# A change to a kernel

A Trainium2 kernel in raw Bass. Each change is traced through the code before it is run; then its result is given, and at the end why.

## The inputs

From the reference program:

~~~python
D_MODEL = 1024
BATCH = 1
SEQ = 256
DEPTH = 2
HEAD_DIM = 64
MIX_WIDTH = D_MODEL
DIFF_WIDTH = MIX_WIDTH // 2
DIFF_HEADS = DIFF_WIDTH // (2 * HEAD_DIM)
SWA_WIDTH = MIX_WIDTH - DIFF_WIDTH
SWA_Q_HEADS = SWA_WIDTH // HEAD_DIM
SWA_KV_HEADS = 2
SWA_GROUP = SWA_Q_HEADS // SWA_KV_HEADS
WINDOW = 128
BLOCK = 128
D_FF = ((8 * D_MODEL // 3 + 127) // 128) * 128
ROPE_THETA = 10000.0
ALPHA = (2.0 * DEPTH) ** 0.25
BETA = (8.0 * DEPTH) ** -0.25
LN_EPS = 1e-5
RMS_EPS = 1e-5
DQ = DIFF_HEADS * 2 * HEAD_DIM
DK = DIFF_HEADS * 2 * HEAD_DIM
DV = DIFF_HEADS * 2 * HEAD_DIM
SQ = SWA_Q_HEADS * HEAD_DIM
SK = SWA_KV_HEADS * HEAD_DIM
SV = SWA_KV_HEADS * HEAD_DIM
IN_COLS = DQ + DK + DV + SQ + SK + SV
CHUNK = 64
D_A = D_MODEL // 2
S5_H = 16
S5_G = D_A // S5_H
S5_P = 64
DT_MIN = 1e-3
DT_MAX = 1e-1
D_B = D_MODEL - D_A
POOL_WINDOWS = (2, 4, 8, 16)
POOL_GROUPS = len(POOL_WINDOWS)
POOL_C = D_B // POOL_GROUPS
SB_HEADS = 16
SB_HEAD_DIM = D_MODEL // SB_HEADS
TOP_K = 2
def setup_inputs(seed=0):
    out = dict(first_inputs(seed))
    for name, value in second_inputs(seed + 1).items():
        if name != "x":
            out[name + "_2"] = value
    return out
def setup_inputs(seed=0):
    import zlib
    import numpy as np
    out = dict(_drawn_inputs(seed))
    spreads = {}
    factors = {'swa_sink': 8.0,
     's5_lambda_re_2': 8.0,
     's5_b_im_2': 2.894,
     's5_c_re_2': 2.69,
     's5_c_im_2': 3.368,
     'ln_ffn_g_2': 3.963}
    for name, (base, spread) in spreads.items():
        noise = np.random.default_rng([zlib.crc32(name.encode()), seed]).standard_normal(out[name].shape)
        drawn = base * np.exp(spread * noise) if base else spread * noise
        out[name] = jnp.asarray(drawn.astype(out[name].dtype))
    for name, factor in factors.items():
        out[name] = (out[name] * factor).astype(out[name].dtype)
    return out
~~~

## The kernel

This version passes the check below. Parts that the changes do not touch are left out, as marked.

~~~python
import math
from contextlib import ExitStack, contextmanager
import numpy as np
import concourse.bass as bass
from concourse import mybir
ALU = mybir.AluOpType
ACT = mybir.ActivationFunctionType
F32 = mybir.dt.float32
F32R = mybir.dt.float32r
I32 = mybir.dt.int32
AX_X = mybir.AxisListType.X
P = 128
T = 256
TT = T // P
D = 1024
KD = D // P
DEPTH = 2
# ... lines 18 to 27 left out
HD = 64
# ... lines 29 to 33 left out
N_EXPERTS = 16
D_EXPERT = 512
EXPERT_STEPS = D_EXPERT // HALF
# ... lines 37 to 41 left out
S5_TILES = G5 * P5 // P
POOL_WINDOWS = (2, 4, 8, 16)
SLOTS = P
# ... lines 45 to 49 left out
TP_MID = float(np.float32(TWO_PI - TP_HI) * 1.0)
TP_MID = math.floor((TWO_PI - TP_HI) * 2.0 ** 21) / 2.0 ** 21
# ... lines 52 to 58 stand in the diff
    def __call__(self, sem, k=1):
# ... lines 60 to 66 left out
        before = dict(self.n)
# ... lines 68 to 81 left out
class FeedForward(Gated):
# ... lines 83 to 86 left out
    def gate_up(self, i, j, u):
        at = 2 * i + j
# ... lines 89 to 92 left out
    def down(self, i, j):
        at = 2 * i + j
# ... lines 95 to 99 left out
        ins = [w.rearrange("e (u k p) (j c) -> u j e p k c", p=P, u=2, c=HALF) for w in (w1, w3)]
# ... lines 101 to 103 left out
        e, half = i + j // EXPERT_STEPS, j % EXPERT_STEPS
# ... lines 105 to 111 left out
def program(nc, a, out):
    with ExitStack() as ctx:
# ... lines 114 to 117 left out
        def sem(name):
            return ctx.enter_context(nc.semaphore(name))
# ... lines 120 to 123 left out
        xt_hi = sb("xt_hi", [P, KD, T], F32R)
        xt_lo = sb("xt_lo", [P, KD, T], F32R)
# ... lines 126 to 135 left out
        cst = sb("cst", [P, C_END])
# ... lines 137 to 142 left out
        pool_w = sb("pool_w", [P, 4, P])
        rw_hi = sb("rw_hi", [P, KD, N_EXPERTS], F32R)
        rw_lo = sb("rw_lo", [P, KD, N_EXPERTS], F32R)
        before = sb("before", [P, N_EXPERTS, N_EXPERTS])
        half_pi = sb("half_pi", [P, 1])
        position = sb("position", [P, TT], I32)
        work = nc.alloc_sbuf_tensor_at("work", [P, 14336], F32, offset=WORK_AT)
        slot_mem = nc.alloc_sbuf_tensor_at("slot_mem", [P, 11744], F32R, offset=WORK_AT)
        overflow = sb("overflow", [P, 1], I32)
        y_bank = [[bank(f"y{t}{c}") for c in range(2)] for t in range(TT)]
        h_bank = [bank(f"h{t}") for t in range(TT)]
        turn_bank = [bank(f"turn{t}") for t in range(TT)]
# ... lines 155 to 158 left out
        const_loaded = sem("const_loaded")
        const_made = sem("const_made")
        gb_loaded = sem("gb_loaded")
        x_loaded = sem("x_loaded")
        first_half = sem("first_half")
# ... lines 164 to 173 left out
        xt_hi_ready = sem("xt_hi_ready")
        xt_lo_ready = sem("xt_lo_ready")
        tile_taken = sem("tile_taken")
        dve_link = sem("dve_link")
        act_link = sem("act_link")
        pool_link = sem("pool_link")
# ... lines 180 to 183 left out
        lam_sums = sem("lam_sums")
        lam_exps = sem("lam_exps")
        row_ready = sem("row_ready")
# ... lines 187 to 203 left out
        s5_loaded = sem("s5_loaded")
# ... lines 205 to 207 left out
        wide_turned = sem("wide_turned")
        wide_copied = sem("wide_copied")
        turns_ready = sem("turns_ready")
        trig_ready = sem("trig_ready")
        bu_ready = sem("bu_ready")
        scan_ready = sem("scan_ready")
# ... lines 214 to 219 stand in the diff
        routed = sem("routed")
# ... lines 221 to 227 left out
        all_half = [sem(f"all_half{l}") for l in range(DEPTH)]
        slots_ready = [sem(f"slots_ready{l}") for l in range(DEPTH)]
        gathered = [sem(f"gathered{l}") for l in range(DEPTH)]
        xe_ready = [sem(f"xe_ready{l}") for l in range(DEPTH)]
        first_gates = [sem(f"first_gates{l}") for l in range(DEPTH)]
        turn_taken = [sem(f"turn_taken{l}") for l in range(DEPTH)]
        last_out = [sem(f"last_out{l}") for l in range(DEPTH)]
        ye_hi_ready = [sem(f"ye_hi_ready{l}") for l in range(DEPTH)]
        ye_lo_ready = [sem(f"ye_lo_ready{l}") for l in range(DEPTH)]
        block = ctx.enter_context(nc.Block())
        ff = [[FeedForward(a["ffn1_w_in"][l], a["ffn1_w_out"][l]), FeedForward(a["ffn2_w_in"][l], a["ffn2_w_out"][l])]
# ... lines 239 to 243 left out
        def _(sp):
            seen = Tally(sp)
            n = [0]
            def load(*pieces):
                s = n[0] % RAW
                if n[0] >= RAW:
                    sp.wait_ge(lo_ready, seen(lo_ready))
                k = pieces[0].shape[1]
                dst = raw[s][:, :].rearrange("p (k c) -> p k c", k=k)
                c = UNIT // k // len(pieces)
                for q, src in enumerate(pieces):
                    sp.dma_start(dst[:, :, q * c:(q + 1) * c], src).then_inc(unit_loaded[s], 32 // len(pieces))
                n[0] += 1
# ... lines 257 to 298 left out
        def carve(tensor, at, *dims):
            n = int(np.prod(dims))
            v = tensor[:, at:at + n]
            if len(dims) == 1:
                return v
            names = "abcd"[:len(dims)]
# ... lines 305 to 311 stand in the diff
        kt1 = carve(work, 7680, 6, T)
# ... lines 313 to 327 left out
        ab_row = carve(work, 2048, TT, D)
# ... lines 329 to 335 stand in the diff
        n5 = carve(work, 12288, 2, 2, T)
        st5 = carve(work, 13312, 2, 2, T)
        b_nat = carve(work, 8192, 2, 16, 16)
        bb_wide = carve(work, 8704, 2, 16, 32)
# ... lines 340 to 346 stand in the diff
        sub_g = carve(params, 512, DEPTH, P)
        sink = carve(params, 768, DEPTH, SWA_Q)
        router_w = carve(params, 784, KD, N_EXPERTS)
        router_b = carve(params, 912, N_EXPERTS)
        lam_re, lam_im, log_dt = (carve(params, 928 + 16 * i, S5_TILES) for i in range(3))
        pool_scale = carve(params, 976, 4)
        d_skip = carve(params, 980, 4)
        N_LOADS = 14
        lam = carve(small, 0, DEPTH)
        lam_e = carve(small, 2, DEPTH, 2)
# ... lines 357 to 390 left out
        def _(pool):
            seen = Tally(pool)
            def link(ins):
                ins.then_inc(pool_link, 1)
                pool.wait_ge(pool_link, seen(pool_link))
            def load(dst, src, to=const_loaded):
                pool.dma_start(dst, src, allow_slow_non_contiguous=True).then_inc(to, 16)
# ... lines 398 to 444 left out
            for l in range(DEPTH):
# ... lines 446 to 453 left out
                if l == DEPTH - 1:
# ... lines 455 to 457 left out
                    pool.affine_select(out=tri_ones[:, 0:P], in_=tri_ones[:, 0:P], compare_op=ALU.not_equal,
                                       fill=-ELSEWHERE, base=0, pattern=[[-1, P]], channel_multiplier=1)\
                        .then_inc(const_made, 1)
# ... lines 461 to 466 stand in the diff
                else:
                    next_ln(a["ln_mix_g_2"][0], a["ln_mix_b_2"][0])
            def load_p(l):
                load(h[:, :, :], a["p_2"][l, 0].rearrange("(t p) c -> p t c", p=P), p_loaded)
            load_p(0)
            for i in range(S5_TILES):
                q, b = i % 4, i % 2
                pool.wait_ge(scan_ready, seen(scan_ready))
# ... lines 475 to 499 stand in the diff
# ... lines 500 to 510 left out
        def _(pe):
# ... lines 512 to 520 left out
            def tile(banks, parts=2, half=None):
                for u in range(parts):
                    w = unit(KD // parts)
                    width = UNIT // (KD // parts)
                    for t in range(TT):
                        for k in range(KD // parts):
                            mm = mm3(pe, banks[t][:, 0:width], xt_part(u * (KD // parts) + k, t), (w[0][:, k], w[1][:, k]),
                                     u == 0 and k == 0, u == parts - 1 and k == KD // parts - 1)
                        if t == 0 and u == parts - 1 and half is not None:
                            mm.then_inc(half, 1)
                    mm.then_inc(unit_used, 1)
# ... lines 532 to 556 left out
            def gated(w, half=first_half):
                def step(j):
                    tile(h_bank, half=half)
                    if j > 0:
                        down(j == 1, False)
                    turn_h()
                for j in range(w.peeled + 1):
                    step(j)
                with seen.loop(w.rounds, [(lo_ready, 6), (h_ready, 2 * TT), (ht_lo_ready, 2)]):
                    step(w.peeled + 1)
                    step(w.peeled + 2)
                n[0] += 6 * (w.rounds - 1)
                down(False, True)
# ... lines 570 to 583 left out
            def turn_rows(get, pairs, b0=0):
                for r in range(pairs):
                    b = (b0 + r) % 2
                    if r >= 2:
                        pe.wait_ge(col_ready, seen(col_ready))
                    for m in range(2):
                        for t in range(TT):
                            mm = pe.transpose(turn_bank[b][:, m * T + t * P:m * T + (t + 1) * P], get(2 * r + m, t),
                                              ident[:, :])
                    mm.then_inc(row_turned, 1)
                pe.wait_ge(col_ready, seen(col_ready, min(2, pairs)))
# ... lines 595 to 646 left out
            def stick_breaking():
# ... lines 648 to 669 left out
                def pv(i):
                    pe.wait_ge(pt_ready, seen(pt_ready))
                    pair, t = i // 2, i % 2
                    for c in range(2):
                        head = 2 * pair + c
                        at = (pair % 2) * T + t * P
                        for k in range(t + 1):
                            mm = pe.matmul(banks[pair // 2][HD * c:HD * c + HD, at:at + P],
# ... lines 678 to 681 left out
                pe.wait_ge(zm_ready, seen(zm_ready, 2))
# ... lines 683 to 690 stand in the diff
                    if r >= 2:
                        pe.wait_ge(wide_copied, seen(wide_copied))
                    for c in range(4):
# ... lines 694 to 696 left out
                            block = c_wide[:, r % 2, c, :]
# ... lines 698 to 705 stand in the diff
                        pe.wait_ge(scan_ready, seen(scan_ready))
                    for ri in range(2):
                        mm = pe.matmul(h_bank[i % 2][:, ri * T:(ri + 1) * T], bb_t[32 * q:32 * q + 32, ri, c, :],
                                       ab_t[32 * q:32 * q + 32, c, :], start=True, stop=True)
                    mm.then_inc(bu_ready, 1)
                def outputs(i):
                    c, q = i // 4, i % 4
                    pe.wait_ge(st_ready, seen(st_ready, 2))
                    for ri in range(2):
# ... lines 715 to 738 stand in the diff
                for t in range(TT):
# ... lines 740 to 766 left out
            def gathered_experts(l):
                turn, into_h, z = turn_bank[0], h_bank[0], (h_bank[1], turn_bank[1])
                def gather(q, b, dst):
                    for part in range(2):
                        for m in range(2):
                            at = (2 * part + m) * SLOTS
# ... lines 773 to 878 left out
        def _(act):
            seen = Tally(act)
            n = [0]
            def link(ins):
                ins.then_inc(act_link, 1)
                act.wait_ge(act_link, seen(act_link))
            def split(times=1):
                for _ in range(times):
                    s, r = n[0] % SPLIT, n[0] % RAW
                    act.wait_ge(unit_loaded[r], seen(unit_loaded[r], 32))
                    if n[0] >= SPLIT:
                        act.wait_ge(unit_used, seen(unit_used))
                    act.activation(hi[s][:, :], raw[r][:, :], ACT.Copy).then_inc(hi_ready, 1)
# ... lines 892 to 898 stand in the diff
                    split(1 if j == 0 else 2)
                    act.wait_ge(half, seen(half))
                    silu(0)
                    act.wait_ge(unit_used, seen.ahead(unit_used, 2 if j == 0 else 1))
                    silu(1)
                    split()
                    act.wait_ge(h_turned, seen(h_turned))
                    act.activation(ht_hi[:, :, :].rearrange("p k t -> p (k t)"), turn_bank[0][:, :], ACT.Copy)\
# ... lines 907 to 912 stand in the diff
                n[0] += 6 * (w.rounds - 1)
                if w is not moe[-1]:
                    split()
            def turned_to_xt():
                for t in range(TT):
                    for b in range(2):
                        act.wait_ge(x_turned, seen(x_turned))
                        act.activation(xt_hi[:, 4 * b:4 * b + 4, t * P:(t + 1) * P],
                                       turn_bank[b][:, :].rearrange("p (k t) -> p k t", k=4), ACT.Copy)\
                            .then_inc(xt_hi_ready, 1)
            def turned_rows(dsts):
                for r, dst in enumerate(dsts):
                    act.wait_ge(row_turned, seen(row_turned))
                    src = turn_bank[r % 2][:, :].rearrange("p (m t) -> p m t", m=2)
                    if len(dst.shape) == 3:
                        ins = act.activation(dst, src, ACT.Copy)
                    else:
                        for c in range(2):
# ... lines 931 to 937 stand in the diff
                act.wait_ge(act_link, seen(act_link))
                act.activation(rope[:, 0], rot[:, 0, 0:TT * HD].rearrange("p (t d) -> p t d", t=TT), ACT.Sin,
                               bias=half_pi[:, 0:1], scale=-1.0).then_inc(sines, 1)
            def hybrid(l):
                split(9)
                turned_rows([qz1[:, 0:2], qz1[:, 2:4], kt1[:, 0:2], kt1[:, 2:4], qz1[:, 4:6], qz1[:, 6:8], kt1[:, 4:6]])
                def exps(i):
                    b = i % 2
                    act.wait_ge(neg_ready, seen(neg_ready))
                    for c in range(2):
                        src = h_bank[b][:, c * T:(c + 1) * T] if i < 8 else e1[:, b, c]
# ... lines 949 to 953 left out
                def copies(i):
                    act.wait_ge(prob_turned, seen(prob_turned))
                    width = T if i < 8 else 2 * T
                    act.activation(pt1[:, i % 2, 0:width], turn_bank[i % 2][:, 0:width], ACT.Copy).then_inc(pt_ready, 1)
# ... lines 958 to 972 left out
            def stick_breaking():
                for j in range(6):
                    split(2)
                    if 1 <= j <= 4:
                        dst = (qz2, kt2)[(j - 1) // 2]
# ... lines 978 to 980 left out
                def logs(i):
# ... lines 982 to 986 left out
                    act.activation(v, v, ACT.Ln, bias=1.0).then_inc(sp_ready, 1)
                def weights(i):
                    b, n_keys = i % 2, (i % 2 + 1) * P
                    act.wait_ge(arg_ready, seen(arg_ready))
                    act.activation(w2[:, b, :, 0:n_keys], zm[:, b, :, 0:n_keys], ACT.Exp).then_inc(w_ready, 1)
                def copies(i):
                    act.wait_ge(prob_turned, seen(prob_turned))
                    for c in range(2):
                        at = slice(c * T, c * T + (i % 2 + 1) * P)
# ... lines 996 to 1005 left out
                for b in range(4):
                    act.activation(xt_hi[:, 2 * b:2 * b + 2, :],
# ... lines 1008 to 1016 stand in the diff
                act.wait_ge(s5_dve, seen(s5_dve))
# ... lines 1018 to 1038 stand in the diff
                act.activation(g5, g5, ACT.Sigmoid, scale=GELU_C).then_inc(s5_act, 1)
                act.wait_ge(s5_dve, seen(s5_dve))
                act.activation(xt_hi[:, 0:4, :], y5, ACT.Copy).then_inc(xt_hi_ready, 1)
                split()
                wait_units()
                for b in range(2):
                    act.activation(g5[:, 2 * b:2 * b + 2, :], h_bank[b][:, :].rearrange("p (m t) -> p m t", m=2),
# ... lines 1046 to 1056 stand in the diff
                    act.activation(rw_hi[:, :, :], router_w, ACT.Copy).then_inc(rw_hi_ready, 1)
# ... lines 1058 to 1060 left out
                for t in range(TT):
                    act.activation(xr[:, 0, t], x[:, t, :], ACT.Copy).then_inc(x_high, 1)
# ... lines 1063 to 1082 left out
            def gathered_experts(l):
# ... lines 1084 to 1091 left out
                def step(e, s, prev=True, next_=True):
# ... lines 1093 to 1104 left out
                    act.activation(ht_hi[:, :, 0:SLOTS], turn_bank[0][:, 0:2 * SLOTS].rearrange("p (k c) -> p k c", k=2),
                                   ACT.Copy).then_inc(ht_hi_ready, 1)
# ... lines 1107 to 1126 left out
                if l < DEPTH - 1:
# ... lines 1128 to 1144 stand in the diff
                turned_to_xt()
                before_experts(l)
                experts(l)
                if l < DEPTH - 1:
                    turned_to_xt()
        @block.vector
        def _(dve):
            seen = Tally(dve)
            n = [0]
            def link(ins):
                ins.then_inc(dve_link, 1)
                dve.wait_ge(dve_link, seen(dve_link))
            def split(times=1):
                for _ in range(times):
                    s, r = n[0] % SPLIT, n[0] % RAW
                    dve.wait_ge(hi_ready, seen(hi_ready))
                    dve.tensor_tensor(lo[s][:, :], raw[r][:, :], hi[s][:, :].bitcast(F32), ALU.subtract)\
                        .then_inc(lo_ready, 1)
                    n[0] += 1
            def wait_units():
                dve.wait_ge(unit_used, n[0] - AHEAD)
            def low_h():
                dve.wait_ge(ht_hi_ready, seen(ht_hi_ready))
# ... lines 1168 to 1174 stand in the diff
                        dve.wait_ge(gate_ready, seen(gate_ready))
                        up = h_bank[t][:, HALF:2 * HALF]
                        if w.experts:
                            e = i + j // EXPERT_STEPS
                            g = gates[:, t, e:e + 1] if isinstance(e, int) else gates[:, t, bass.ds(e, 1)]
                            ins = dve.scalar_tensor_tensor(out=h[:, t], in0=up, scalar=g, in1=gate_act[:, t],
                                                           op0=ALU.mult, op1=ALU.mult)
                        else:
                            ins = dve.tensor_tensor(h[:, t], up, gate_act[:, t], ALU.mult)
                        ins.then_inc(h_ready, 1)
                    split()
# ... lines 1186 to 1191 stand in the diff
                n[0] += 6 * (w.rounds - 1)
                if w is not moe[-1]:
                    split()
            def norm(k, coef, done, split_ahead=AHEAD):
                for t in range(TT):
# ... lines 1197 to 1200 left out
                    for c in range(2):
                        v = x[:, t, c * 512:(c + 1) * 512]
                        dve.scalar_tensor_tensor(out=v, in0=v, scalar=coef, in1=y_bank[t][c][:, :],
                                                 op0=ALU.mult, op1=ALU.add).then_inc(dve_link, 1)
# ... lines 1205 to 1216 left out
            def low_xt():
                for t in range(TT):
                    for b in range(2):
                        dve.wait_ge(xt_hi_ready, seen(xt_hi_ready))
                        at = (slice(None), slice(4 * b, 4 * b + 4), slice(t * P, (t + 1) * P))
# ... lines 1222 to 1229 left out
            def make_tables():
                dve.wait_ge(const_loaded, 16 * N_LOADS)
                prod = rot[:, 0, 0:DEPTH * 2 * HD].rearrange("p (l i d) -> p l i d", l=DEPTH, i=2)
                for l in range(DEPTH):
                    v = lam_in[:, l].rearrange("p (i j) d -> p j i d", j=2)
                    link(dve.tensor_tensor(prod[:, l], v[:, 0], v[:, 1], ALU.mult))
                dve.tensor_reduce(lam_e, prod, AX_X, ALU.add).then_inc(lam_sums, 1)
                dve.wait_ge(lam_exps, 1)
                for l in range(DEPTH):
                    link(dve.tensor_tensor(lam[:, l:l + 1], lam_e[:, l, 0:1], lam_e[:, l, 1:2], ALU.subtract))
                    link(dve.tensor_scalar(lam[:, l:l + 1], lam[:, l:l + 1], lambda_init(l), None, ALU.add))
                    link(dve.tensor_scalar(sub_g[:, l], sub_g[:, l], 1.0 - lambda_init(l), None, ALU.mult))
                link(dve.tensor_scalar(neg_sink, sink, -1.0, None, ALU.mult))
                pos = small[:, 52:54]
                link(dve.tensor_copy(pos, position[:, :]))
                ang = rot[:, 1, 0:TT * 32].rearrange("p (t f) -> p t f", t=TT)
                whole = rot[:, 1, 64:64 + TT * 32].rearrange("p (t f) -> p t f", t=TT)
                red = rot[:, 1, 128:128 + TT * 32].rearrange("p (t f) -> p t f", t=TT)
                for t in range(TT):
                    link(dve.tensor_scalar(ang[:, t], freq, pos[:, t:t + 1], None, ALU.mult))
                link(reduce_angle(red, ang, whole))
                link(dve.tensor_copy(rope[:, 0, :, 0:32], red))
                dve.tensor_copy(rope[:, 0, :, 32:64], red).then_inc(angles, 1)
                dve.wait_ge(sines, 1)
                link(dve.tensor_scalar(rope[:, 1, :, 0:32], rope[:, 1, :, 0:32], -1.0, None, ALU.mult))
# ... lines 1255 to 1335 left out
            def stick_breaking():
# ... lines 1337 to 1356 left out
                def exponents(i):
                    b, n_keys = i % 2, (i % 2 + 1) * P
                    dve.wait_ge(sp_ready, seen(sp_ready))
                    if i >= 2:
                        dve.wait_ge(prob_turned, 16 * DEPTH + i - 1)
# ... lines 1362 to 1364 left out
                    for c in range(2):
                        dve.tensor_tensor_scan(w2[:, b, c, 0:n_keys][:, ::-1], before[:, 1, 0:1].broadcast_to([P, n_keys]),
                                               soft[:, b, c, 0:n_keys][:, ::-1], 0.0, ALU.mult, ALU.add).then_inc(dve_link, 1)
                    dve.wait_ge(dve_link, seen(dve_link, 2))
                    dve.tensor_tensor(z, z, w2[:, b, :, 0:n_keys], ALU.subtract).then_inc(arg_ready, 1)
# ... lines 1370 to 1374 left out
                for b in range(4):
                    dve.wait_ge(xt_hi_ready, seen(xt_hi_ready))
                    dve.tensor_tensor(xt_lo[:, 2 * b:2 * b + 2, :],
# ... lines 1378 to 1385 stand in the diff
                reduce_angle(r5, ang5, k5).then_inc(s5_dve, 1)
# ... lines 1387 to 1390 left out
                link(dve.tensor_tensor(den, den, tmpb, ALU.add))
# ... lines 1392 to 1395 left out
                link(dve.tensor_scalar(lbr, lbr, 1.0, None, ALU.subtract))
                for f, (u, v), op in ((fre, (lam_re, lam_im), ALU.add), (fim, (lam_im, lam_re), ALU.subtract)):
                    link(dve.tensor_tensor(tmpa, lbr, u, ALU.mult))
                    link(dve.tensor_tensor(tmpb, lbi, v, ALU.mult))
                    first, second = (tmpa, tmpb) if op is ALU.add else (tmpb, tmpa)
                    link(dve.tensor_tensor(f, first, second, op))
                    link(dve.tensor_tensor(f, f, den, ALU.mult))
                dve.wait_ge(s5_loaded, 16 * 4)
                link(dve.memset(bb_wide, 0.0))
                f_re = fre.rearrange("p (i o) -> p i o", o=1).broadcast_to([P, 16, 16])
                f_im = fim.rearrange("p (i o) -> p i o", o=1).broadcast_to([P, 16, 16])
                for ri in range(2):
                    link(dve.tensor_tensor(bb_tmp[:, 0], b_nat[:, ri], f_re, ALU.mult))
                    link(dve.tensor_tensor(bb_tmp[:, 1], b_nat[:, 1 - ri], f_im, ALU.mult))
                    for g in range(2):
                        r = slice(P5 * g, P5 * g + P5)
                        link(dve.tensor_tensor(bb_wide[r, ri, :, 16 * g:16 * g + 16], bb_tmp[r, 0], bb_tmp[r, 1],
                                               ALU.subtract if ri == 0 else ALU.add))
                    for g in range(2):
# ... lines 1415 to 1434 stand in the diff
                        if i > 0:
# ... lines 1436 to 1442 stand in the diff
                        dve.tensor_tensor(m5[:, 0, 1], m5[:, 0, 1], m5[:, 1, 0], ALU.subtract).then_inc(dve_link, 1)
                        dve.wait_ge(dve_link, seen(dve_link, 2))
                        if i >= 2:
                            dve.wait_ge(st_ready, 2 * (i - 1))
                        for ri in range(2):
                            ins = dve.tensor_tensor_scan(s5[:, i % 2, ri], mag5[:, i:i + 1].broadcast_to([P, T]),
                                                         m5[:, 0, ri], 0.0, ALU.mult, ALU.add)
                        ins.then_inc(scan_ready, 1)
                dve.wait_ge(y_part, S5_TILES)
# ... lines 1452 to 1461 left out
                dve.wait_ge(xt_hi_ready, seen(xt_hi_ready))
                dve.tensor_tensor(xt_lo[:, 0:4, :], y5, xt_hi[:, 0:4, :].bitcast(F32), ALU.subtract).then_inc(xt_lo_ready, 1)
                split()
                dve.wait_ge(s5_act, seen(s5_act, 2))
# ... lines 1466 to 1477 stand in the diff
                    dve.wait_ge(rw_hi_ready, 1)
                    dve.tensor_tensor(rw_lo[:, :, :], router_w, rw_hi[:, :, :].bitcast(F32), ALU.subtract)\
                        .then_inc(rw_lo_ready, 1)
                split(1)
                if l == 0:
                    dve.wait_ge(const_made, 8)
# ... lines 1484 to 1487 left out
                bias = router_b.rearrange("p (o e) -> p o e", o=1).broadcast_to([P, TT, N_EXPERTS])
# ... lines 1489 to 1570 left out
            def gathered_experts(l):
# ... lines 1572 to 1618 left out
                if l < DEPTH - 1:
# ... lines 1620 to 1634 stand in the diff
                (s5_and_pool, stick_breaking)[l]()
# ... lines 1636 to 1646 left out
def constants():
# ... lines 1648 to 1658 stand in the diff
          "pool_scale_2", "ab_w_out_2", "sb_w_qkv_2", "sb_w_out_2", "ln_mix_g_2", "ln_mix_b_2", "ln_ffn_g_2",
          "ln_ffn_b_2", "router_w_2", "router_bias_2", "moe_w1_2", "moe_w3_2", "moe_w2_2", "ple_w_proj_2",
          "ple_w_gate_2"]
def kernel(**inputs):
# ... lines 1663 to 1671 stand in the diff
    program(nc, aps, out)
    r = run_bass_kernel_spmd(nc, [arrays], core_ids=[0])
    return r.results[0]["out"]
~~~

## The check

Each version is built for the chip and then run in the instruction-level simulator with its race detector on. The run must end, and the outputs must be finite and agree with the reference within bounds. A version can fail by a data race, a semaphore race, a deadlock, NaN or inf, wrong values, a read of memory that it has not written, or a refusal by the build. The simulator fills memory that was never written with NaN and refuses most reads of bytes that still belong to an earlier tile.

## Change 1, to the kernel above

~~~diff
--- before.py
+++ after.py
@@ -52,7 +52,7 @@
 TP_LO = TWO_PI - TP_HI - TP_MID
 GELU_C = 2.0 * math.sqrt(2.0 / math.pi)
 WORK_AT = 171968
-C_FREQ, C_TIME, C_COUNT, C_PAR, C_END = 0, 32, 288, 352, 354
+C_FREQ, C_TIME, C_PAR, C_END = 0, 32, 288, 290
 class Tally:
     def __init__(self, engine):
         self.engine, self.n, self.term = engine, {}, {}
@@ -214,6 +214,7 @@
         st_ready = sem("st_ready")
         y_part = sem("y_part")
         pooled = sem("pooled")
+        pooled_ready = sem("pooled_ready")
         pool_mixed = sem("pool_mixed")
         rw_hi_ready = sem("rw_hi_ready")
         rw_lo_ready = sem("rw_lo_ready")
@@ -305,7 +306,6 @@
             return v.rearrange(f"p ({' '.join(names)}) -> p {' '.join(names)}",
                                **{k: d for k, d in zip(names[1:], dims[1:])})
         freq, time_row = cst[:, C_FREQ:C_FREQ + 32], cst[:, C_TIME:C_TIME + T]
-        count_ratio = carve(cst, C_COUNT, 4, 16)
         parity = cst[:, C_PAR:C_PAR + 2]
         qk = carve(work, 0, TT, 1792)
         qz1 = carve(work, 3584, 8, 2, T)
@@ -329,7 +329,8 @@
         ab_t = carve(work, 0, 8, T)
         bb_t = carve(work, 4096, 2, 4, P)
         c_t = carve(work, 5120, 2, 4, P)
-        trig = carve(work, 6144, 2, 4, T)
+        trig = [carve(work, at, 2, 4, T) for at in (6144, 2048)]
+        pool_mat = carve(work, 12288, 4, TT, T)
         th = carve(work, 8192, 2, 4, T)
         m5 = carve(work, 10240, 2, 2, T)
         s5 = carve(work, 11264, 2, 2, T)
@@ -340,7 +341,6 @@
         c_nat = carve(work, 9728, 2, 4, P5)
         c_wide = carve(work, 10240, 2, 4, P)
         bb_tmp = carve(work, 11264, 2, 16, 16)
-        pool_pad = [carve(work, 6144 + 1088 * i, 4, 16 + T) for i in range(2)]
         y5 = carve(work, 8320, 4, T)
         g5 = carve(work, 9344, 4, T)
         lam_in = carve(params, 0, DEPTH, 4, HD)
@@ -461,6 +461,7 @@
                     for i, n in enumerate(("re", "im")):
                         load(b_nat[:, i], a[f"s5_b_{n}_2"][0].rearrange("(i g) p h -> (g p) i h", g=2), s5_loaded)
                         load(c_nat[:, i], a[f"s5_c_{n}_2"][0].rearrange("(c g) h p -> (g h) c p", c=4), s5_loaded)
+                    load(pool_mat, a["window_matrices"], s5_loaded)
                 ln_rstd(4 * LN_EPS)
                 if l < DEPTH - 1:
                     next_ln(a["ln_g"][l + 1, 0], a["ln_b"][l + 1, 0])
@@ -475,25 +476,13 @@
                 if i > 0:
                     pool.wait_ge(st_ready, 2 * i)
                 for j in range(2):
-                    pool.tensor_tensor(n5[:, j], s5[:, b], trig[:, j, q:q + 1, :].broadcast_to([P, 2, T]), ALU.mult)\
+                    pool.tensor_tensor(n5[:, j], s5[:, b], trig[i // 4 % 2][:, j, q:q + 1, :].broadcast_to([P, 2, T]), ALU.mult)\
                         .then_inc(pool_link, 1)
                 pool.wait_ge(pool_link, seen(pool_link, 2))
                 if i >= 2:
                     pool.wait_ge(y_part, seen(y_part))
                 pool.tensor_tensor(st5[:, b, 0], n5[:, 0, 0], n5[:, 1, 1], ALU.subtract).then_inc(st_ready, 1)
                 pool.tensor_tensor(st5[:, b, 1], n5[:, 0, 1], n5[:, 1, 0], ALU.add).then_inc(st_ready, 1)
-            for pad in pool_pad:
-                pool.memset(pad[:, :, 0:16], 0.0).then_inc(pool_link, 1)
-            pool.tensor_copy(pool_pad[0][:, :, 16:], ab_t[:, 4:8, :]).then_inc(pool_link, 1)
-            pool.wait_ge(pool_link, seen(pool_link, 3))
-            for g, w in enumerate(POOL_WINDOWS):
-                src, dst = pool_pad[g % 2], pool_pad[(g + 1) % 2]
-                link(pool.tensor_tensor(dst[:, g:4, 16:], src[:, g:4, 16:], src[:, g:4, 16 - w // 2:16 + T - w // 2], ALU.add))
-            for g, w in enumerate(POOL_WINDOWS):
-                s = pool_pad[(g + 1) % 2][:, g, 16:]
-                link(pool.tensor_tensor(s[:, 0:16], s[:, 0:16], count_ratio[:, g], ALU.mult))
-                link(pool.tensor_scalar(s, s, 1.0 / w, None, ALU.mult))
-                pool.tensor_tensor(s, s, ab_t[:, 4 + g], ALU.subtract).then_inc(pooled, 1)
             ln_rstd(LN_EPS)
             next_ln(a["ln_ffn_g_2"][0], a["ln_ffn_b_2"][0])
             ln_rstd(LN_EPS)
@@ -683,8 +672,6 @@
                 pe.wait_ge(xt_lo_ready, seen(xt_lo_ready, 4))
                 matrix()
             def s5_and_pool():
-                for j in range(2):
-                    tile([y_bank[t][j] for t in range(TT)])
                 pe.wait_ge(wide_ready, 4)
                 for r in range(4):
                     src = (bb_wide, c_wide)[r // 2]
@@ -698,8 +685,18 @@
                         mm = pe.transpose(turn_bank[r % 2][:, c * P:(c + 1) * P], block, ident[:, :])
                     mm.then_inc(wide_turned, 1)
                 pe.wait_ge(wide_copied, seen(wide_copied, 2))
-                pe.wait_ge(row_ready, seen(row_ready, 2 * TT))
-                turn_rows(lambda m, t: ab_row[:, t, m * P:(m + 1) * P], 4)
+                for j in range(2):
+                    tile([y_bank[t][j] for t in range(TT)])
+                pe.wait_ge(row_ready, seen(row_ready, TT))
+                turn_rows(lambda m, t: ab_row[:, t, m * P:(m + 1) * P], 2)
+                pe.wait_ge(row_ready, seen(row_ready, TT))
+                pe.wait_ge(s5_loaded, 16 * 5)
+                for g in range(4):
+                    for k in range(TT):
+                        mm = pe.matmul(y_bank[1][g // 2][:, (g % 2) * T:(g % 2 + 1) * T],
+                                       ab_row[:, k, (4 + g) * P:(5 + g) * P], pool_mat[:, g, k, :], start=k == 0,
+                                       stop=k == TT - 1)
+                mm.then_inc(pooled, 1)
                 def inputs(i):
                     c, q = i // 4, i % 4
                     if i >= 2:
@@ -715,24 +712,25 @@
                         mm = pe.matmul(y_bank[0][c // 2][32 * q:32 * q + 32, (c % 2) * T:(c % 2 + 1) * T],
                                        c_t[:, ri, c, 32 * q:32 * q + 32], st5[:, i % 2, ri], start=ri == 0, stop=ri == 1)
                     mm.then_inc(y_part, 1)
-                for i in range(S5_TILES + 1):
+                for i in range(S5_TILES + 2):
                     if i < S5_TILES:
                         inputs(i)
-                    if i > 0:
-                        outputs(i - 1)
-                for g in range(4):
-                    pe.wait_ge(pooled, seen(pooled))
-                    mm = pe.matmul(turn_bank[g // 2][:, (g % 2) * T:(g % 2 + 1) * T], pool_w[:, g, :],
-                                   pool_pad[(g + 1) % 2][:, g, 16:], start=True, stop=True)
-                mm.then_inc(pool_mixed, 1)
+                    if i >= 2:
+                        outputs(i - 2)
+                    if i == 1:
+                        pe.wait_ge(pooled_ready, 2)
+                        for g in range(4):
+                            mm = pe.matmul(turn_bank[g // 2][:, (g % 2) * T:(g % 2 + 1) * T], pool_w[:, g, :],
+                                           ab_t[:, 4 + g, :], start=True, stop=True)
+                        mm.then_inc(pool_mixed, 1)
                 w = unit(4)
-                pe.wait_ge(xt_lo_ready, seen(xt_lo_ready))
+                pe.wait_ge(xt_lo_ready, seen(xt_lo_ready, 2))
                 for m in range(4):
                     for k in range(4):
                         mm = mm3(pe, h_bank[m // 2][:, (m % 2) * T:(m % 2 + 1) * T],
                                  [v[:, k, m * P:(m + 1) * P] for v in w], (xt_hi[:, k, :], xt_lo[:, k, :]), k == 0, k == 3)
                 mm.then_inc(unit_used, 1)
-                pe.wait_ge(xt_lo_ready, seen(xt_lo_ready, 2))
+                pe.wait_ge(xt_lo_ready, seen(xt_lo_ready))
                 matrix()
             def before_experts():
                 pe.wait_ge(rw_lo_ready, 1)
@@ -892,7 +890,7 @@
                     n[0] += 1
             def wait_units():
                 act.wait_ge(unit_used, n[0] - AHEAD)
-            def gated(w, half=first_half):
+            def gated(w, half=first_half, aside=None):
                 def silu(t):
                     act.activation(gate_act[:, t], h_bank[t][:, 0:HALF], ACT.Silu).then_inc(gate_ready, 1)
                 def step(j):
@@ -907,6 +905,8 @@
                         .then_inc(ht_hi_ready, 1)
                 for j in range(w.peeled + 1):
                     step(j)
+                    if j == 1 and aside is not None:
+                        aside()
                 with seen.loop(w.rounds, [(s, 32) for s in unit_loaded] + [(unit_used, 6), (half, 2), (h_turned, 2)]):
                     step(1)
                     step(1)
@@ -931,7 +931,11 @@
                             rows = slice(HD * c, HD * c + HD)
                             ins = act.activation(dst[rows, :, c], src[rows], ACT.Copy)
                     ins.then_inc(col_ready, 1)
-            def make_rope():
+            def make_tables():
+                act.wait_ge(const_loaded, 16 * N_LOADS)
+                act.wait_ge(const_made, 7)
+                act.wait_ge(lam_sums, 1)
+                act.activation(lam_e, lam_e, ACT.Exp).then_inc(lam_exps, 1)
                 act.wait_ge(angles, seen(angles))
                 act.activation(rope[:, 1], rope[:, 0], ACT.Sin).then_inc(act_link, 1)
                 link(act.activation(rot[:, 0, 0:TT * HD].rearrange("p (t d) -> p t d", t=TT), rope[:, 0], ACT.Abs))
@@ -1008,9 +1012,7 @@
                                    y_bank[b // 2][b % 2][:, :].rearrange("p (k t) -> p k t", k=2), ACT.Copy)\
                         .then_inc(xt_hi_ready, 1)
                 split(4)
-            def s5_and_pool():
-                split(4)
-                act.wait_ge(s5_loaded, 16 * 4)
+            def s5_parameters():
                 act.activation(dt5, log_dt, ACT.Exp).then_inc(s5_act, 1)
                 act.wait_ge(s5_dve, seen(s5_dve))
                 act.activation(mag5, tmpa, ACT.Exp).then_inc(s5_act, 1)
@@ -1018,21 +1020,37 @@
                 act.activation(sin5, r5, ACT.Sin).then_inc(s5_act, 1)
                 link(act.activation(abs5, r5, ACT.Abs))
                 act.activation(cos5, abs5, ACT.Sin, bias=half_pi[:, 0:1], scale=-1.0).then_inc(s5_act, 1)
+            def s5_and_pool():
                 for r in range(4):
                     act.wait_ge(wide_turned, seen(wide_turned))
                     dst = (bb_t, c_t)[r // 2][:, r % 2]
                     act.activation(dst, turn_bank[r % 2][:, :].rearrange("p (c m) -> p c m", c=4), ACT.Copy,
                                    scale=-1.0 if r == 3 else 1.0).then_inc(wide_copied, 1)
-                turned_rows([ab_t[:, 2 * r:2 * r + 2, :] for r in range(4)])
-                for c in range(4):
+                def sines_of(c):
                     act.wait_ge(turns_ready, seen(turns_ready))
-                    if c > 0:
-                        act.wait_ge(st_ready, 8 * c)
-                    act.activation(trig[:, 1], th[:, 0], ACT.Sin, scale=6.283185).then_inc(act_link, 1)
+                    if c >= 2:
+                        act.wait_ge(st_ready, 8 * (c - 1))
+                    act.activation(trig[c % 2][:, 1], th[:, 0], ACT.Sin, scale=6.283185).then_inc(act_link, 1)
                     link(act.activation(th[:, 1], th[:, 0], ACT.Abs))
                     act.wait_ge(act_link, seen(act_link))
-                    act.activation(trig[:, 0], th[:, 1], ACT.Sin, bias=half_pi[:, 0:1], scale=-6.283185)\
+                    act.activation(trig[c % 2][:, 0], th[:, 1], ACT.Sin, bias=half_pi[:, 0:1], scale=-6.283185)\
                         .then_inc(trig_ready, 1)
+                split(2)
+                sines_of(0)
+                split(2)
+                turned_rows([ab_t[:, 2 * r:2 * r + 2, :] for r in range(2)])
+                act.wait_ge(pooled, 1)
+                for b in range(2):
+                    act.activation(ab_t[:, 4 + 2 * b:6 + 2 * b, :], y_bank[1][b][:, :].rearrange("p (g t) -> p g t", g=2),
+                                   ACT.Copy).then_inc(pooled_ready, 1)
+                sines_of(1)
+                act.wait_ge(pool_mixed, 1)
+                for g in range(4):
+                    ins = act.activation(xt_hi[:, 4 + g, :], turn_bank[g // 2][:, (g % 2) * T:(g % 2 + 1) * T], ACT.Copy,
+                                         scale=pool_scale[:, g:g + 1])
+                ins.then_inc(xt_hi_ready, 1)
+                for c in range(2, 4):
+                    sines_of(c)
                 act.wait_ge(s5_dve, seen(s5_dve))
                 act.activation(g5, y5, ACT.Square).then_inc(s5_act, 1)
                 act.wait_ge(s5_dve, seen(s5_dve))
@@ -1046,11 +1064,6 @@
                                    ACT.Sigmoid).then_inc(s5_act, 1)
                 act.wait_ge(s5_dve, seen(s5_dve))
                 act.activation(xt_hi[:, 0:4, :], y5, ACT.Copy).then_inc(xt_hi_ready, 1)
-                act.wait_ge(pool_mixed, 1)
-                for g in range(4):
-                    ins = act.activation(xt_hi[:, 4 + g, :], turn_bank[g // 2][:, (g % 2) * T:(g % 2 + 1) * T], ACT.Copy,
-                                         scale=pool_scale[:, g:g + 1])
-                ins.then_inc(xt_hi_ready, 1)
                 split(4)
             def before_experts(l):
                 if l == 0:
@@ -1128,17 +1141,12 @@
                     split()
             split(AHEAD)
             turned_to_xt()
-            act.wait_ge(const_loaded, 16 * N_LOADS)
-            act.wait_ge(const_made, 7)
-            act.wait_ge(lam_sums, 1)
-            act.activation(lam_e, lam_e, ACT.Exp).then_inc(lam_exps, 1)
-            make_rope()
             for l in range(DEPTH):
-                gated(ff[l][0])
+                gated(ff[l][0], aside=make_tables if l == 0 else None)
                 turned_to_xt()
                 hybrid(l)
                 turned_to_xt()
-                gated(ff[l][1])
+                gated(ff[l][1], aside=s5_parameters if l == DEPTH - 1 else None)
                 turned_to_xt()
             for l in range(DEPTH):
                 (s5_and_pool, stick_breaking)[l]()
@@ -1168,7 +1176,7 @@
                 dve.tensor_tensor(ht_lo[:, :, :].rearrange("p k t -> p (k t)"), turn_bank[0][:, :],
                                   ht_hi[:, :, :].bitcast(F32).rearrange("p k t -> p (k t)"), ALU.subtract)\
                     .then_inc(ht_lo_ready, 1)
-            def gated(w):
+            def gated(w, aside=None):
                 def step(i, j):
                     split(1 if j == 0 else 2)
                     for t in range(TT):
@@ -1186,6 +1194,8 @@
                     low_h()
                 for j in range(w.peeled + 1):
                     step(0, j)
+                    if j == 1 and aside is not None:
+                        aside()
                 with seen.loop(w.rounds, [(hi_ready, 6), (gate_ready, 2 * TT), (ht_hi_ready, 2)]) as i:
                     step(i, w.peeled + 1)
                     step(i, w.peeled + 2)
@@ -1378,8 +1388,7 @@
                                       y_bank[b // 2][b % 2][:, :].rearrange("p (k t) -> p k t", k=2),
                                       xt_hi[:, 2 * b:2 * b + 2, :].bitcast(F32), ALU.subtract).then_inc(xt_lo_ready, 1)
                 split(4)
-            def s5_and_pool():
-                split(4)
+            def s5_parameters():
                 dve.wait_ge(s5_act, seen(s5_act))
                 link(dve.tensor_tensor(ang5, lam_im, dt5, ALU.mult))
                 dve.tensor_tensor(tmpa, lam_re, dt5, ALU.mult).then_inc(s5_dve, 1)
@@ -1415,20 +1424,32 @@
                         ins = dve.tensor_scalar(c_wide[:, ri, :, P5 * g:P5 * g + P5], c_nat[:, ri], parity[:, g:g + 1],
                                                 None, ALU.mult)
                         ins.then_inc(wide_ready, 1)
-                wait_units()
-                for j in range(2):
-                    for t in range(TT):
-                        dve.tensor_copy(ab_row[:, t, j * 512:(j + 1) * 512], y_bank[t][j][:, :]).then_inc(row_ready, 1)
-                dve.wait_ge(wide_turned, 4)
-                for c in range(4):
-                    if c > 0:
-                        dve.wait_ge(trig_ready, c)
+            def s5_and_pool():
+                def angles_of(c):
                     phi = phi5[:, 4 * c:4 * c + 4].rearrange("p (i o) -> p i o", o=1).broadcast_to([P, 4, T])
                     time = time_row.rearrange("p (o t) -> p o t", o=1).broadcast_to([P, 4, T])
                     link(dve.tensor_tensor(th[:, 0], phi, time, ALU.mult))
                     link(dve.tensor_scalar(th[:, 1], th[:, 0], ROUND, ROUND, ALU.add, ALU.subtract))
                     dve.tensor_tensor(th[:, 0], th[:, 0], th[:, 1], ALU.subtract).then_inc(turns_ready, 1)
+                dve.wait_ge(wide_turned, 4)
+                angles_of(0)
+                for j in range(2):
+                    split(2)
+                    wait_units()
+                    for t in range(TT):
+                        dve.tensor_copy(ab_row[:, t, j * 512:(j + 1) * 512], y_bank[t][j][:, :]).then_inc(row_ready, 1)
+                for c in range(4):
                     dve.wait_ge(trig_ready, c + 1)
+                    if c < 3:
+                        angles_of(c + 1)
+                    if c == 1:
+                        dve.wait_ge(xt_hi_ready, seen(xt_hi_ready))
+                        for g in range(4):
+                            ins = dve.scalar_tensor_tensor(out=xt_lo[:, 4 + g, :],
+                                                           in0=turn_bank[g // 2][:, (g % 2) * T:(g % 2 + 1) * T],
+                                                           scalar=pool_scale[:, g:g + 1], in1=xt_hi[:, 4 + g, :].bitcast(F32),
+                                                           op0=ALU.mult, op1=ALU.subtract)
+                        ins.then_inc(xt_lo_ready, 1)
                     for q in range(4):
                         i = 4 * c + q
                         dve.wait_ge(bu_ready, seen(bu_ready))
@@ -1436,7 +1457,7 @@
                             dve.wait_ge(scan_ready, i)
                         bu = h_bank[i % 2][:, :].rearrange("p (c t) -> p c t", c=2)
                         for j in range(2):
-                            dve.tensor_tensor(m5[:, j], bu, trig[:, j, q:q + 1, :].broadcast_to([P, 2, T]), ALU.mult)\
+                            dve.tensor_tensor(m5[:, j], bu, trig[c % 2][:, j, q:q + 1, :].broadcast_to([P, 2, T]), ALU.mult)\
                                 .then_inc(dve_link, 1)
                         dve.wait_ge(dve_link, seen(dve_link, 2))
                         dve.tensor_tensor(m5[:, 0, 0], m5[:, 0, 0], m5[:, 1, 1], ALU.add).then_inc(dve_link, 1)
@@ -1466,12 +1487,6 @@
                 dve.tensor_tensor(y5, y5, g5, ALU.mult).then_inc(s5_dve, 1)
                 dve.wait_ge(xt_hi_ready, seen(xt_hi_ready))
                 dve.tensor_tensor(xt_lo[:, 0:4, :], y5, xt_hi[:, 0:4, :].bitcast(F32), ALU.subtract).then_inc(xt_lo_ready, 1)
-                dve.wait_ge(xt_hi_ready, seen(xt_hi_ready))
-                for g in range(4):
-                    ins = dve.scalar_tensor_tensor(out=xt_lo[:, 4 + g, :], in0=turn_bank[g // 2][:, (g % 2) * T:(g % 2 + 1) * T],
-                                                   scalar=pool_scale[:, g:g + 1], in1=xt_hi[:, 4 + g, :].bitcast(F32),
-                                                   op0=ALU.mult, op1=ALU.subtract)
-                ins.then_inc(xt_lo_ready, 1)
                 split(4)
             def before_experts(l):
                 if l == 0:
@@ -1620,15 +1635,14 @@
                     split()
             split(AHEAD)
             low_xt()
-            make_tables()
             for l in range(DEPTH):
-                gated(ff[l][0])
+                gated(ff[l][0], aside=make_tables if l == 0 else None)
                 norm(3 * l, 2 * ALPHA, x_ready)
                 low_xt()
                 hybrid(l)
                 norm(3 * l + 1, ALPHA, x_ready)
                 low_xt()
-                gated(ff[l][1])
+                gated(ff[l][1], aside=s5_parameters if l == DEPTH - 1 else None)
                 norm(3 * l + 2, 2 * ALPHA, x_ready)
                 low_xt()
             for l in range(DEPTH):
@@ -1648,11 +1662,14 @@
     c = np.zeros((P, C_END), np.float32)
     c[:, C_FREQ:C_FREQ + 32] = np.power(np.float32(10000.0), -np.arange(0, HD, 2, dtype=np.float32) / np.float32(HD))
     c[:, C_TIME:C_TIME + T] = np.arange(T)
-    for g, w in enumerate(POOL_WINDOWS):
-        c[:, C_COUNT + 16 * g:C_COUNT + 16 * g + 16] = w / np.minimum(np.arange(16) + 1, w).astype(np.float32)
     for g in range(2):
         c[:, C_PAR + g] = (np.arange(P) // H5) % 2 == g
     return c
+def window_matrices():
+    token, time = np.arange(T)[:, None], np.arange(T)[None, :]
+    m = [((token <= time) & (token > time - w)) / np.minimum(time + 1, w).astype(np.float32) - (token == time)
+         for w in POOL_WINDOWS]
+    return np.stack(m).astype(np.float32).reshape(len(POOL_WINDOWS), TT, P, T).transpose(2, 0, 1, 3)
 _NAMES = ["x", "positions", "w_in", "w_out", "diff_lambda", "diff_subln_g", "swa_sink", "ffn1_w_in", "ffn1_w_out",
           "ffn2_w_in", "ffn2_w_out", "ln_g", "ln_b", "p_2", "ab_w_in_2", "s5_lambda_re_2", "s5_lambda_im_2",
           "s5_log_dt_2", "s5_b_re_2", "s5_b_im_2", "s5_c_re_2", "s5_c_im_2", "s5_d_2", "s5_w_glu_2", "pool_w_2",
@@ -1663,9 +1680,9 @@
     import concourse.bacc as bacc
     from concourse.bass_utils import run_bass_kernel_spmd
     nc = bacc.Bacc("TRN2", target_bir_lowering=False, num_devices=1)
-    inputs = {**inputs, "constants": constants()}
+    inputs = {**inputs, "constants": constants(), "window_matrices": window_matrices()}
     arrays, aps = {}, {}
-    for name in _NAMES + ["constants"]:
+    for name in _NAMES + ["constants", "window_matrices"]:
         arrays[name] = np.ascontiguousarray(inputs[name])
         aps[name] = nc.dram_tensor(name, arrays[name].shape, mybir.dt.from_np(arrays[name].dtype), kind="ExternalInput").ap()
     out = nc.dram_tensor("out", (1, T, D), F32, kind="ExternalOutput").ap()
~~~

### Trace

1. Hunks in order.
 - `cst` loses `C_COUNT`; `C_END` falls from 354 to 290.
 - Semaphore `pooled_ready` is added.
 - `trig` becomes two buffers at work 6144 and 2048. `pool_mat` is added at 12288. `pool_pad` goes.
 - The Pool engine gains a fifth load on `s5_loaded`, reads `trig[i // 4 % 2]`, and loses the window sums.
 - PE does the wide transposes before the tiles, the window matmuls into `y_bank[1]`, the mixing at i == 1, and `outputs` two trips late.
 - ScalarE and VectorE get `aside` calls in `gated`; `s5_parameters` is split off and `sines_of`/`angles_of` are reordered.
 - The host adds `window_matrices`.

2. Work map, in fp32 columns. `ab_t` is 0–2048, `ab_row` and `trig[1]` are 2048–4096, `bb_t` 4096–5120, `c_t` 5120–6144, `trig[0]` 6144–8192, `th` 8192–10240, `m5` 10240–11264, `s5` 11264–12288. `n5` is 12288–13312 and `st5` 13312–14336. `pool_mat` needs 4·2·256 = 2048, so 12288–14336. It ends exactly at the 14336 of `work`. Within this map two new aliases need an order: `trig[1]` over `ab_row`, and `n5`/`st5` over `pool_mat`.

3. Does `trig[1]` overwrite a live `ab_row`? Its first writer is `sines_of(1)` on ScalarE, after `act.wait_ge(pooled, 1)`. `pooled` is incremented by the last window matmul, and the `turn_rows` transposes precede it on PE. The PSUM page of the Trainium skill states that matmuls complete in program order, so every reader is done.

4. Does `n5` overwrite a live `pool_mat`? Pool writes `n5` after its `scan_ready` wait for i = 0. That scan follows `bu_ready`, incremented by `inputs(0)`, issued on PE after the window matmuls. PE completion order closes it.

5. Window arithmetic. The host array is (4, 2, 128, 256) transposed to (128, 4, 2, 256), matching `pool_mat`. `ab_row[:, k, (4 + g) * P:(5 + g) * P]` is token by channel, so the product is channel by time: window mean minus the row itself, as the removed code computed. Groups g = 0 and 1 share `y_bank[1][0]` but run one after the other, so the second `start` clears bits, not finished data. Columns 0–256 and 256–512 fit the bank.

6. Is `y_bank[1]` free? PE consumes `row_ready` twice by `TT`, four in all, one for each VectorE copy out of the four y banks. With `split(2)` and then `wait_units()`, each j waits for its own tile's two units, as `n` rises by two each time. The order holds.

7. Chunk schedule.
 - c = 0: VectorE does `angles_of(0)` after `wide_turned` reaches 4, so `bb_wide` at 8704 has been read before `th` covers it. ScalarE produces `trig_ready` 1.
 - VectorE then runs `angles_of(1)`, whose `th` overwrite is safe because `trig_ready` follows the last read of `th`, and waits for `bu_ready`.
 - c = 1: `trig_ready` 2 comes from `sines_of(1)`, which needs no Pool progress. VectorE then waits on `xt_hi_ready`, which ScalarE gives after `pool_mixed`; PE gives that at i == 1 after `pooled_ready` 2.
 - `sines_of(2)` rewrites `trig[0]` after `st_ready` 8, meaning Pool has finished the last product pair and its `n5` reads of chunk 0; `turns_ready` 3 follows VectorE's chunk 0.
 - c = 3: `st_ready` 16 guards `trig[1]` in the same way. No cycle appears.

8. Delayed outputs. At i = 2 PE issues `inputs(2)` after one `scan_ready`, then `outputs(0)` after two `st_ready`. Pool at i = 2 waits for one `y_part`, from `outputs(0)`. VectorE's scan at i = 2 waits for `st_ready` 2. At i = 17 PE issues `outputs(15)`, and `y_part` reaches 16. All of it progresses.

9. Are the asides reached and balanced? `down(j == 1, False)` and the loop's `step(w.peeled + 1)` are consistent only with `peeled` at least 1, so j == 1 is inside the peel. In step 1 both engines make three splits, and both enter the aside afterwards. The removed ScalarE wait on `s5_loaded` guarded nothing read there: `log_dt` lies in `params`.

10. Next, the waits attached to the added load. Pool issues four loads on `s5_loaded` (b_re, c_re, b_im, c_im) and then `load(pool_mat, a["window_matrices"], s5_loaded)`. Each goes through `load`, which ends in `.then_inc(to, 16)` with no wait between. The final value is now 80. PE waits `16 * 5`, which is the whole. VectorE, in an unchanged line now inside `s5_parameters`, has `dve.wait_ge(s5_loaded, 16 * 4)`.

11. Can 64 arrive without the first four being complete? The DMA page of the Trainium skill states that a transfer's engines each post +1 independently, that nothing orders transfers across the engines, and that two in-flight transfers sharing a semaphore can let a threshold pass early. With five in flight, `c_im` may stand at 8 of 16 while `pool_mat` has posted 8: 48 + 8 + 8 = 64. In the passing code four loads totalled exactly 64, so the same wait demanded all of them; here different sets of increments meet it.

12. Does another line cover those reads? After the wait VectorE reads `b_nat` and `c_nat` (`c_wide[...]` from `c_nat[:, ri]`). No other printed VectorE wait on `s5_loaded` precedes them. PE's wait for 80 comes later, on another engine, and Pool does not wait for the four before issuing the fifth. `pool_mat` moves 1 MiB, far more than the others, so a real run may well keep the values right, but no printed order makes the threshold unambiguous.

13. Remaining places. `xt_lo_ready` on PE is now consumed as two and then one, against VectorE's pool half, the first y half and the final y half; it matches. `xt_hi[4:8]` is rewritten after `pool_mixed`, behind all tile reads on PE. The readers of work above 12288 in `hybrid`, and the wait before the load, lie in lines left out.

14. Weighing. The arithmetic, aliases and schedule close. The one open fault is `s5_loaded`, whose wait for 64 lies below a total of 80 from five unordered loads, a semaphore race on any schedule by construction. Wrong values would be only a possible consequence. The forecast is a semaphore race; the remaining doubt is whether the detector treats loads from one queue as ordered.

Verdict before the run: it fails with a semaphore race (chance of passing: 22 in 100).

### Result

The version failed with a semaphore race.

~~~text
SemaphoreRace: DVE (I-11526) waits for semaphore $154 s5_loaded >= 64, which can be met by Pool (I-898) (incremented it to 16), Pool (I-899) (incremented it to 32), Pool (I-900) (incremented it to 48), Pool (I-901) (incremented it to 64) and also by Pool (I-899) (incremented it to 32), Pool (I-900) (incremented it to 48), Pool (I-901) (incremented it to 64), Pool (I-902) (incremented it to 80): on hardware the wait may pass after either.
~~~

## Trying a fix

Step 11 found this fault. In the message, I-899 to I-902 can also meet VectorE's `>= 64` on `s5_loaded` without I-898, the first natural-layout load: the fifth load, `pool_mat`, raised the total to 80. A separate semaphore for `pool_mat` restores the four-load total without delaying VectorE behind that matrix.

~~~diff
--- before.py
+++ after.py
@@ -216,4 +216,5 @@
         pooled = sem("pooled")
         pooled_ready = sem("pooled_ready")
+        mat_loaded = sem("mat_loaded")
         pool_mixed = sem("pool_mixed")
         rw_hi_ready = sem("rw_hi_ready")
@@ -462,5 +463,5 @@
                         load(b_nat[:, i], a[f"s5_b_{n}_2"][0].rearrange("(i g) p h -> (g p) i h", g=2), s5_loaded)
                         load(c_nat[:, i], a[f"s5_c_{n}_2"][0].rearrange("(c g) h p -> (g h) c p", c=4), s5_loaded)
-                    load(pool_mat, a["window_matrices"], s5_loaded)
+                    load(pool_mat, a["window_matrices"], mat_loaded)
                 ln_rstd(4 * LN_EPS)
                 if l < DEPTH - 1:
@@ -691,5 +692,5 @@
                 turn_rows(lambda m, t: ab_row[:, t, m * P:(m + 1) * P], 2)
                 pe.wait_ge(row_ready, seen(row_ready, TT))
-                pe.wait_ge(s5_loaded, 16 * 5)
+                pe.wait_ge(mat_loaded, 16)
                 for g in range(4):
                     for k in range(TT):
~~~

`s5_loaded` now ends at 64, so VectorE's wait needs all four loads; `mat_loaded` ends at 16, which PE waits for before reading `pool_mat`. Pool's later `n5` write is still ordered behind those matmuls through `bu_ready` and `scan_ready`. One more semaphore is used, likely well within 256, the core's count, of which some are reserved. The remaining risk is a fault hidden by the first, mainly an alias of `work` above 12288 or an order inside the new asides that rests on left-out lines. Chance of passing: 84 in 100.

The patched version passed the check.

The pass confirms that `s5_loaded` was the fault that the check reported, and shows no second one behind it in the simulator; the patched version was not run on a chip. The patch cures: each wait again asks for its semaphore's whole total, and VectorE need not wait for `pool_mat`. It gives up one more semaphore and no part of the change. The forecast's "well within 256" was marked likely, since left-out lines name other semaphores.

## Why change 1 failed

While four loads made up the total, `16 * 4` was that total, so the wait could pass only when all four loads had landed, which protected VectorE's reads in the earlier passing kernel. The deciding rule is on the DMA page of the Trainium skill: nothing orders DMAs across the 16 engines, and a shared semaphore's threshold can be filled by a later transfer. PE's wait for all five could not protect reads on VectorE. By that page a chip could read stale bytes of `b_nat` or `c_nat` too (not run).

The trace in hindsight. The forecast was right, and steps 10 and 11 decided it. The doubt in step 14, whether loads of one queue count as ordered, is settled: the message does not treat them so. Step 9 infers that `peeled` is at least 1 and step 6 relies on the value of `AHEAD`, and neither value is printed; step 13 leaves the earlier readers above 12288 open. The patched version's pass found no fault there in the simulator.

To carry over. When a change adds a DMA to a semaphore that several loads share, recount the total and check every engine's wait on it: a wait for less than the total can be met without the load it guards, unless the added load is ordered after that wait or after the loads that the wait counts.
